# A change to a kernel

A Trainium2 kernel in raw Bass. Each change is traced through the code before it is run; then its result is given, and at the end why.

## The inputs

From the reference program:

~~~python
D_MODEL = 2048
BATCH = 1
SEQ = 256
DEPTH = 1
DEC_BATCH = 8
DEC_SEQ = 4
PAST_LEN = 1024
PAGE_SIZE = 128
HEAD_DIM = 128
A_GROUPS = ((128, 1), (512, 4), (2048, 16))
A_HPG = 2
A_HEADS = A_HPG * len(A_GROUPS)
A_QBLK = 128
B_HEADS = 4
B_BLOCK = 256
B_TOPK = 3
B_QBLK = 128
C_CHUNK = 128
C_GROUPS = 4
C_GROUP_DIM = 128
C_WIDTH = C_GROUPS * C_GROUP_DIM
D_WINDOWS = (2, 4, 8, 16)
D_GROUP_DIM = 128
D_WIDTH = len(D_WINDOWS) * D_GROUP_DIM
D_STATE = max(D_WINDOWS) - 1
D_FF = 5632
CONV_W = 3
REL_BUCKETS = 32
REL_MAX_EXACT = 16
REL_MAX_DIST = 2048
N_BIAS_HEADS = A_HEADS + B_HEADS
N_BRANCH = 4
EPS = 1e-6
NEG = -1e30
A_W = A_HEADS * HEAD_DIM
A_OUT = A_HPG * HEAD_DIM
B_W = B_HEADS * HEAD_DIM
OFF_AQ = 0
OFF_AK = OFF_AQ + A_W
OFF_AV = OFF_AK + A_W
OFF_BQ = OFF_AV + A_W
OFF_BK = OFF_BQ + B_W
OFF_BV = OFF_BK + B_W
OFF_C = OFF_BV + B_W
OFF_D = OFF_C + 2 * C_WIDTH
OFF_G = OFF_D + D_WIDTH
N_IN = OFF_G + N_BRANCH * D_MODEL
~~~

The reference program's inputs, by name, type and shape:

~~~text
x_prompt: float32 [1, 256, 2048]
x_sample: float32 [8, 4, 2048]
cache_win0: float32 [1, 8, 128, 2, 2, 128]
cache_win1: float32 [1, 8, 512, 2, 2, 128]
cache_win2: float32 [1, 8, 1024, 2, 2, 128]
cache_k: float32 [1, 80, 128, 4, 128]
cache_v: float32 [1, 80, 128, 4, 128]
page_table: int32 [8, 8]
state_pool: float32 [1, 8, 15, 512]
state_conv: float32 [1, 8, 2, 11264]
rel_bias_table: float32 [32, 10]
norm_mix_pre: float32 [1, 2048]
w_in: float32 [1, 2048, 13568]
c_ln_g: float32 [1, 512]
c_ws: float32 [1, 4, 128, 128]
c_bs: float32 [1, 4, 128]
d_w: float32 [1, 4, 128, 128]
d_scale: float32 [1, 512]
p_a: float32 [1, 256, 2048]
p_b: float32 [1, 512, 2048]
p_c: float32 [1, 512, 2048]
p_d: float32 [1, 512, 2048]
w_o: float32 [1, 2048, 2048]
norm_mix_post: float32 [1, 2048]
norm_ffn_pre: float32 [1, 2048]
w_up: float32 [1, 2048, 11264]
conv_w: float32 [1, 3, 11264]
conv_b: float32 [1, 11264]
w_down: float32 [1, 5632, 2048]
norm_ffn_post: float32 [1, 2048]
~~~

## The kernel

This version passes the check below. Parts that the changes do not touch are left out, as marked.

~~~python
from contextlib import ExitStack
import numpy as np
import concourse.bass as bass
from concourse import mybir
F32 = mybir.dt.float32
F32R = mybir.dt.float32r
I32 = mybir.dt.int32
ALU = mybir.AluOpType
ACT = mybir.ActivationFunctionType
AX = mybir.AxisListType
P = 128
D_MODEL, KC = 2048, 16
NP_TOK, NB, NT = 256, 8, 4
NS = NB * NT
TOK = NP_TOK + NS
DILATION = (1, 4, 16)
TAPS = 128
A_HEADS, B_HEADS, HPG = 6, 4, 2
N_HEADS = A_HEADS + B_HEADS
PAST, PAGE, NPG = 1024, 128, 8
WIN_LEN = (128, 512, 1024)
BLOCK_KEYS, N_BLOCKS = 256, 4
D_WIN = (2, 4, 8, 16)
HIST = 15
D_FF = 5632
FC = D_FF // P
SCALE = 128.0 ** -0.5
EPS = 1e-6
NEG = -1e30
Q_A, K_A, V_A, Q_B, K_B, V_B, U_C, V_C, X_D, N_MIX = 0, 6, 12, 18, 22, 26, 30, 34, 38, 42
OFF_G = N_MIX * P
O_CHUNK = (0, 2, 6, 10)
P_CHUNKS = (2, 4, 4, 4)
N_O = 14
SEG = 4
UNIT_COLS = 512
N_RAW, N_SPLIT = 4, 2
U_MIX = 44
U_GATE = U_MIX + 4 * 20
U_FFN = U_GATE + 16
XE = HIST + NP_TOK + NB * (HIST + NT)
XS = HIST + NP_TOK
HW = 2 + NP_TOK + NB * (2 + NT)
HS = 2 + NP_TOK
TAIL = 2 + NB * 2
class Count:
    def __init__(self, sem, known, key):
        self.sem, self.known, self.key = sem, known, key
        self.n, self.round = 0, None
    def step(self, name, by=1):
        self.n += by
        self.known[self.key, name] = (self.n, self.round)
        return by
    def begin(self, loop):
        self.start, self.round = self.n, loop
    def end(self, rounds):
        self.known[self.key, "per", self.round] = self.n - self.start
        self.n = self.start + rounds * (self.n - self.start)
        self.round = None
    def at(self, name, i=None, back=0):
        n, loop = self.known.get((self.key, name), (1, None))
        if loop is None:
            return n
        per = self.known.get((self.key, "per", loop), 0)
        n -= back * per
        assert n >= 0, (self.key, name)
        return n if i is None else i * per + n
def constants():
    def bucket(dist):
        n = np.maximum(dist, 0)
        big = 16 + (np.log(np.maximum(n, 1) / 16) / np.log(128.0) * 16).astype(np.int64)
        return np.where(n < 16, n, np.minimum(big, 31))
    def onehot(dist, ok):
        dist, ok = np.broadcast_arrays(np.asarray(dist), np.asarray(ok))
        rows = np.where(ok, bucket(dist), 32)
        return (rows[None] == np.arange(33).reshape((33,) + (1,) * rows.ndim)).astype(np.float32)
# ... lines 77 to 95 left out
    return {"c_prompt": prompt.reshape(33, 4 * 384), "c_sample": sample, "c_ramp": ramp,
            "c_spread": spread, "c_same": same, "c_rank": np.tile(np.arange(1, 5, dtype=np.float32), (16, 1))}
S_PAST, S_W0 = 0, PAST + 3
S_W1, S_W2 = S_W0 + 131, S_W0 + 259
S_CAUSAL = S_W2 + 64
S_SELF = S_CAUSAL + NT * NB * NS
S_ALL = S_SELF + NT * NB * NS
def build(nc, known, d, o, ctx):
    def sem(name):
        return ctx.enter_context(nc.semaphore(name))
    base = (nc.sbuf_base + 63) // 32 * 32
    CH = TOK * 4
    R_XN = base
    R_Z = R_XN + 2 * KC * CH
    R_RAW = R_Z + 49152
    R_SPLIT = R_RAW + N_RAW * 8192
    R_M = R_SPLIT + 2 * N_SPLIT * 8192
    R_VTOK = R_M + N_O * CH
    R_U = R_VTOK + 2 * 1280 * 4 + 256
    R_SMALL = R_M + 2 * KC * CH
    assert R_U + 10240 <= R_SMALL
    def sb(name, shape, dt, at):
        return nc.alloc_sbuf_tensor_at(name, shape, dt, offset=at)
    small = [R_SMALL]
    def keep(name, shape, dt=F32):
        n = 4
        for s in shape[1:]:
            n *= s
        at = small[0]
        small[0] += (n + 31) // 32 * 32
        return sb(name, shape, dt, at)
    xn_hi = sb("xn_hi", [P, KC, TOK], F32R, R_XN)
    xn_lo = sb("xn_lo", [P, KC, TOK], F32R, R_XN + KC * CH)
    Z = sb("Z", [P, N_MIX, TOK], F32, R_Z)
# ... lines 130 to 141 left out
    U = sb("U", [P, N_HEADS, 256], F32, R_U)
# ... lines 143 to 149 left out
    Lp = sb("Lp", [P, 2, 768], F32, R_SPLIT)
    PTp = sb("PTp", [P, 2, 768], F32, R_SPLIT + 6144)
# ... lines 152 to 154 left out
    v_tok = sb("v_tok", [P, 2, 1280], F32, R_VTOK)
    O = sb("O", [P, N_O, TOK], F32, R_M)
    oh_sample = sb("oh_sample", [65, S_ALL], F32, R_RAW)
    oh_r = sb("oh_r", [65, S_ALL], F32R, R_RAW + (S_ALL * 4 + 31) // 32 * 32)
    QA = 176
# ... lines 160 to 187 left out
    H = [sb(f"H{s}", [P, 4, HW], F32, R_M + 4896 * s) for s in range(2)]
# ... lines 189 to 220 left out
    col = keep("col", [P, 16])
# ... lines 222 to 228 left out
    NORM = {"mix_pre": 0, "mix_post": 16, "ffn_pre": 32, "ffn_post": 48, "c_ln": 64, "d_scale": 68}
    ps = nc.alloc_psum_tensor("ps", [P, 8, 512], F32)
    u_dram = nc.dram_tensor("u_dram", [N_HEADS, P, 384], F32)
    x_dram = nc.dram_tensor("x_dram", [P, KC, TOK], F32)
    def view(t, n_part, off, dims):
        a = t[:]
        return bass.AP(a.tensor, a.offset + off, [[a.ap[0][0], n_part]] + dims)
# ... lines 236 to 259 left out
    conv_step = sem("conv_step")
    gelu_done, act_f, act_hi_ready, act_ready = sem("gelu_done"), sem("act_f"), sem("act_hi_ready"), sem("act_ready")
    block = ctx.enter_context(nc.Block())
    def store(e, dst, src):
        n_stored[0] += 16
        e.dma_start(dst, src).then_inc(stored, 16)
    units = []
    for slot in range(HPG):
        for m in range(2):
            units.append(([(Q_A + 2 * g + slot, K_A + 2 * g + slot, 2 * g + slot, 2 * g + slot) for g in range(3)],
                          slot, m))
    for h in range(B_HEADS):
        for m in range(2):
            units.append(([(Q_B + h, K_B + h, A_HEADS + h, A_HEADS + h)], 2 + h, m))
    NU = len(units)
    def unit_no(u0, per, i, j):
        if isinstance(i, int):
            return u0 + per * i + j, (u0 + per * i + j) // N_RAW, j % N_RAW, j % N_SPLIT
        return i * per + (u0 + j), i * (per // N_RAW) + (u0 + j) // N_RAW, j % N_RAW, j % N_SPLIT
    def ffn_unit(i, j):
        if isinstance(i, int) and i == 0:
            return unit_no(U_FFN, 12, 0, j)
        return unit_no(U_FFN - 4, 12, i, j)
    def sample_steps(i, last):
        def name(x):
            return ("last", x) if last else x
        def at(count, x, back=0):
            if not last:
                return count.at(x, i, back=back)
            return count.at(x, NB - 2) if back else count.at(("last", x))
        return name, at
    @block.sync
    def _(sp):
        sp.dma_start(x_nat[:, 0:2, :], d["x_prompt"][0].rearrange("(m p) c -> p m c", p=P)).then_inc(landed["x"], 16)
        sp.dma_start(x_nat[0:NS, 2, :], d["x_sample"].rearrange("n t c -> (n t) c")).then_inc(landed["x"], 16)
        def load(no, src):
            u, _, slot, _ = no
            if not isinstance(u, int) or u >= N_RAW:
                need = u - (N_RAW - 1)
                if not isinstance(need, int):
                    need = sp.snap(sp.to_reg(need))
                    sp.wait_ge(landed["x"], 32)
                sp.wait_ge(lo_ready, need)
            sp.dma_start(w_raw[slot][:, 0:src.shape[1], 0:src.shape[2]], src).then_inc(w_landed[slot], 16)
        def rows(w, r0, k, c0, n=UNIT_COLS):
            return w[bass.ds(r0, k * P), bass.ds(c0, n)].rearrange("(k p) c -> p k c", p=P)
        w_in, w_up, w_down = d["w_in"][0], d["w_up"][0], d["w_down"][0]
        def mix_group(i, h, g):
            for j in range(4):
                load(unit_no(4, 8, i, 4 * h + j), rows(w_in, j * 512, SEG, g * UNIT_COLS))
# ... lines 310 to 314 left out
        for s in range(4):
            sp.wait_ge(u_stored[s], 16 * len(range(s, N_HEADS, 4)))
        sp.dma_start(U[:, :, :], bass.AP(u_dram.ap().tensor, P - 1, [[383, P], [P * 384, N_HEADS], [1, 256]]))\
            .then_inc(landed["u"], 16)
# ... lines 319 to 322 left out
        def store(dst, src):
            n_stored[0] += 16
            sp.dma_start(dst, src).then_inc(stored, 16)
        for m in range(2):
            sp.wait_ge(act.sem, act.at(("k_tok", m)))
            sp.wait_ge(dve.sem, dve.at(("v_tok", m)))
            for g in range(3):
                if g == 0 and m == 0:
# ... lines 331 to 337 left out
        sp.wait_ge(act.sem, act.at(("k_tok", 2)))
        sp.wait_ge(dve.sem, dve.at(("v_tok", 2)))
        for g in range(3):
            L = WIN_LEN[g] + (NT if g == 2 else 0)
# ... lines 342 to 357 left out
        for row, dst, n in ((0, 0, 32), (0, 32, 32), (32, 64, 1)):
            sp.dma_start(oh_sample[dst:dst + n, :], d["c_sample"][row:row + n, :]).then_inc(landed["oh_sample"], 16)
        sp.wait_ge(pe.sem, pe.at(("PV", NU - 1)))
        sp.wait_ge(dve.sem, dve.at(("P", NU - 1)))
        sp.wait_ge(pool.sem, pool.at("z_own"))
        sp.wait_ge(landed["pages"], 16)
        def page_loads(n, cache, half, slot):
            for q in range(4):
                page = sp.value_load(pages[0:1, bass.ds(n * NPG + (4 * half + q), 1)], min_val=0,
                                     max_val=cache.shape[0] - 1)
                sp.dma_start(kv[slot][:, q:q + 1, :], cache[bass.ds(page, 1)].rearrange("a p h e -> p a (h e)"))\
                    .then_inc(kv_landed[slot], 16)
        def window_loads(i, v):
            cols = slice(256 * v, 256 * v + 256)
            sp.dma_start(kv[2][:, :, cols], d["cache_win1"][0, bass.ds(i, 1), :, v]
                         .rearrange("a (p r) h e -> p (a r) (h e)", r=4)).then_inc(win_landed[v][0], 16)
            sp.dma_start(kv[3][0:64, :, cols], d["cache_win2"][0, bass.ds(i, 1), :, v]
                         .rearrange("a (p r) h e -> p (a r) (h e)", r=16)[:, 0:4, :]).then_inc(win_landed[v][1], 16)
            sp.dma_start(win0[:, cols], d["cache_win0"][0, bass.ds(i, 1), :, v].rearrange("a p h e -> p (a h e)"))\
                .then_inc(win_landed[v][2], 16)
        def next_keys(i, half):
            need = i * 8 + (4 * half + 4)
            if not isinstance(i, int):
                need = sp.snap(sp.to_reg(need))
                sp.wait_ge(landed["pages"], 16)
            sp.wait_ge(keys_turned, need)
            page_loads(i + 1, d["cache_k"][0], half, half)
        def sample_loads(i, first, last):
            def used(x):
                return pe.at(x, NB - 2) if last else pe.at(x, i, back=1)
# ... lines 388 to 421 left out
        def up(i):
            for v in range(2):
                for j in range(4):
                    load(ffn_unit(i, 4 * v + j), rows(w_up, j * 512, SEG, i * UNIT_COLS + v * D_FF))
        def down(i):
            for j in range(4):
                load(ffn_unit(i, 8 + j if not (isinstance(i, int) and i == 11) else j),
                     rows(w_down, i * 512 - 512, SEG, j * UNIT_COLS))
# ... lines 430 to 511 left out
        def sample_queries(i):
            if not isinstance(i, int):
                e.wait_ge(pe.sem, pe.at("own_b", i, back=1))
            e.tensor_copy(qs_b[:, :], view(qpad_b, P, i * 64, [[1, 64]])).then_inc(q_put, 1)
            if not isinstance(i, int):
                e.wait_ge(pe.sem, pe.at("s_a", i, back=1))
            e.tensor_copy(qs_a[:, :], view(qpad_a, P, i * QA, [[1, QA]])).then_inc(q_put, 1)
# ... lines 519 to 549 left out
    def _(e):
# ... lines 551 to 570 left out
        def hi(no, k=SEG, n=UNIT_COLS):
            u, r, slot, s = no
            e.wait_ge(w_landed[slot], r * 16 + 16)
            if not isinstance(u, int) or u >= N_SPLIT:
                e.wait_ge(unit_done, u - 1)
            e.activation(w_hi[s][:, 0:k, 0:n], w_raw[slot][:, 0:k, 0:n], ACT.Copy).then_inc(hi_ready, 1)
        def squares(tag, src, sq, q, ready):
            for s, v in ready:
                e.wait_ge(s, v)
            e.activation(sq[:, q], src[:, 4 * q:4 * q + 4, :], ACT.Square).then_inc(act.sem, act.step((tag, "sq", q)))
        def root(tag):
            e.wait_ge(dve.sem, dve.at((tag, "var")))
            e.activation(stat[:, 1, :], stat[:, 0, :], ACT.Sqrt).then_inc(act.sem, act.step((tag, "sd")))
        def norm_hi(tag, src, q):
            e.wait_ge(dve.sem, dve.at((tag, "w", 4 * q + 3)))
            e.activation(xn_hi[:, 4 * q:4 * q + 4, :], src[:, 4 * q:4 * q + 4, :], ACT.Copy)\
                .then_inc(act.sem, act.step((tag, "hi", q)))
        for c in range(1, KC, 2):
            e.wait_ge(pe.sem, pe.at(("xT", c)))
            e.activation(x_T[:, c, :], ps[:, 5, 0:TOK], ACT.Copy).then_inc(act.sem, act.step(("x_T", c)))
        e.wait_ge(dve.sem, dve.at(("x_T", KC - 2)))
        e.wait_ge(act.sem, act.at(("x_T", KC - 1)))
# ... lines 593 to 598 left out
        def bias_rows(h0, h1):
            for h in range(h0, h1):
                e.wait_ge(pe.sem, pe.at(("urow", h)))
                if h >= 4:
                    e.wait_ge(u_stored[h % 4], 16 * (h // 4))
                e.activation(urow[:, h % 4, :], ps[:, 4 + h % 3, 0:384], ACT.Copy)\
                    .then_inc(act.sem, act.step(("urow", h)))
            for h in range(h0, h1):
                e.wait_ge(act.sem, act.at(("urow", h)))
                e.dma_start(u_dram.ap()[h], urow[:, h % 4, :]).then_inc(u_stored[h % 4], 16)
# ... lines 609 to 614 left out
        def z_out(g, side, n, done):
            e.wait_ge(unit_done, done)
            e.activation(Z[:, bass.ds(g * 4, n), :], ps[:, 4 * side:4 * side + n, 0:TOK], ACT.Copy).then_inc(z_copied, 1)
        hi(unit_no(0, 8, 0, 2))
        bias_rows(6, 9)
# ... lines 620 to 640 left out
        for m in range(3):
            n = P if m < 2 else NS
            e.wait_ge(pe.sem, pe.at(("tok", 2 * m)))
            e.activation(k_tok[0:n, m, :], view(ps, n, 0, [[1, 1280]]), ACT.Copy)\
                .then_inc(act.sem, act.step(("k_tok", m)))
        e.wait_ge(dve.sem, dve.at("xc"))
# ... lines 647 to 649 left out
        e.wait_ge(pe.sem, pe.at("ws_T"))
        e.activation(ws_T[:, :, :], view(ps, P, 6 * 512, [[P, 4], [1, P]]), ACT.Copy)\
            .then_inc(act.sem, act.step("ws_T"))
        e.wait_ge(pe.sem, pe.at("xdT"))
        e.activation(xd_rows[0:HIST, 0, :], ps[0:HIST, 7, :], ACT.Copy).then_inc(act.sem, act.step("xd_prompt"))
        e.activation(xd_rows[:, 1, :], ps[0:NS, 3, :], ACT.Copy).then_inc(act.sem, act.step("xd_own"))
        e.wait_ge(landed["x_saved"], 16)
        for c in range(4):
            e.wait_ge(pe.sem, pe.at(("dy", c)))
            e.activation(O[:, 10 + c, :], ps[:, (1, 2, 6, 7)[c], 0:TOK], ACT.Identity,
                         scale=gains[:, NORM["d_scale"] + c:NORM["d_scale"] + c + 1])\
                .then_inc(act.sem, act.step(("od", c)))
        def prompt_out(k):
            groups, oc, m = units[k]
            e.wait_ge(pe.sem, pe.at(("PV", k)))
            e.activation(O[:, oc, m * P:m * P + P], ps[:, 3 * (k % 2), 384:512], ACT.Copy)\
                .then_inc(act.sem, act.step(("O", k)))
        for k, (groups, oc, m) in enumerate(units):
            n = len(groups) * (m + 1) * P
            e.wait_ge(dve.sem, dve.at(("nm", k)))
            e.activation(Lp[:, k % 2, 0:n], Lp[:, k % 2, 0:n], ACT.Exp, bias=col[:, k % 2:k % 2 + 1],
                         accum_out=col[:, 2 + k % 2:3 + k % 2]).then_inc(act.sem, act.step(("E", k)))
            if k:
                prompt_out(k - 1)
            e.wait_ge(pe.sem, pe.at(("PT", k)))
            e.activation(PTp[:, k % 2, 0:n], view(ps, P, 6 * 512, [[1, n]]), ACT.Copy)\
                .then_inc(act.sem, act.step(("pt", k)))
        prompt_out(NU - 1)
        e.wait_ge(dve.sem, dve.at(("P", NU - 1)))
        e.wait_ge(stored, n_stored[1])
        e.activation(own_hi[:, :], v_own[:, 768:1280], ACT.Copy).then_inc(act.sem, act.step("own_hi"))
        def even_keys(n8, q):
            e.wait_ge(keys_turned, n8 + (q + 1))
            e.activation(kt_b[:, 0, :], ps[:, q % 3, :], ACT.Copy).then_inc(keys_even, 1)
        def sample(i, last):
            name, at = sample_steps(i, last)
            for b in (0, 2):
                e.wait_ge(pe.sem, at(pe, ("kTa", b)))
                e.activation(kt_a[:, b, :], ps[:, (8 + b) % 3, :], ACT.Copy).then_inc(act.sem, act.step(name(("kt_a", b))))
            if not last:
                even_keys(i * 8 + 8, 0)
            for half in range(2):
                e.wait_ge(kv_landed[4 + half], i * 64 + 64)
                e.activation(v_hi[half][:, :, :], kv[4 + half][:, :, :], ACT.Copy)\
                    .then_inc(act.sem, act.step(name(("v_hi", half))))
            if not last:
                even_keys(i * 8 + 8, 2)
            e.wait_ge(dve.sem, at(dve, "nm_b"))
            e.activation(L_b[:, :], L_b[:, :], ACT.Exp, bias=col[0:16, 0:1], accum_out=col[0:16, 1:2])\
                .then_inc(act.sem, act.step(name("E_b")))
            e.wait_ge(dve.sem, at(dve, "nm_a"))
            e.activation(L_a[:, :], L_a[:, :], ACT.Exp, bias=col[0:8, 3:4], accum_out=col[0:8, 4:5])\
                .then_inc(act.sem, act.step(name("E_a")))
            if not last:
                even_keys(i * 8 + 8, 4)
            e.wait_ge(pe.sem, at(pe, "ptb"))
            e.activation(pt_b[:, 0:8, 0:16], view(ps, P, 7 * 512, [[16, 8], [1, 16]]), ACT.Copy)\
                .then_inc(act.sem, act.step(name("pt_b0")))
            e.activation(pt_b[0:NS, 8, 0:16], ps[0:NS, 7, 128:144], ACT.Copy)\
# ... lines 709 to 732 left out
        with e.Fori(0, 4) as i:
# ... lines 734 to 746 left out
            e.wait_ge(merged_f, i + 1)
            e.activation(M_hi[:, bass.ds(i * 4, 4), :], acc[:, :, :], ACT.Copy).then_inc(merged_hi, 1)
        e.wait_ge(merged_lo, 4)
        e.dma_start(x1[:, :, :], x_dram.ap()).then_inc(landed["x_back"], 16)
# ... lines 751 to 770 left out
        def h_out(i, s, done):
            e.wait_ge(unit_done, done)
            e.wait_ge(conv_step, i * 24)
            e.wait_ge(tails_put, i * 6)
            e.wait_ge(pool.sem, pool.at(("H0", 1)))
            src = ps[:, 4 * s:4 * s + 4, :]
            e.activation(H[s][:, :, 2:HS], src[:, :, 0:NP_TOK], ACT.Copy).then_inc(h_copied, 1)
            e.activation(view(H[s], P, HS + 2, [[HW, 4], [NT + 2, NB], [1, NT]]),
                         view(ps, P, 2048 * s + NP_TOK, [[512, 4], [NT, NB], [1, NT]]), ACT.Copy).then_inc(h_copied, 1)
        def act_high(i):
            e.wait_ge(act_f, i)
            e.activation(act_hi[:, :, 0:NP_TOK], hc[0][:, :, 0:NP_TOK], ACT.Copy).then_inc(act_hi_ready, 1)
            e.activation(view(act_hi, P, NP_TOK, [[TOK, 4], [NT, NB], [1, NT]]),
                         view(hc[0], P, HS, [[HW, 4], [NT + 2, NB], [1, NT]]), ACT.Copy).then_inc(act_hi_ready, 1)
        def ffn_round(i):
            down = not isinstance(i, int) or i > 0
# ... lines 787 to 833 left out
    def _(e):
        def lo(no, k=SEG, n=UNIT_COLS):
            u, _, slot, s = no
            e.wait_ge(hi_ready, u + 1)
            e.tensor_tensor(w_lo[s][:, 0:k, 0:n], w_raw[slot][:, 0:k, 0:n], w_hi[s][:, 0:k, 0:n].bitcast(F32),
                            ALU.subtract).then_inc(lo_ready, 1)
        def variance(tag, bank, n, name):
            e.wait_ge(pe.sem, pe.at(name))
            e.tensor_scalar(stat[:, 0, :], ps[:, bank, 0:TOK], 1.0 / n, EPS, ALU.mult, ALU.add)\
                .then_inc(dve.sem, dve.step((tag, "var")))
        def rstd(tag):
            e.wait_ge(act.sem, act.at((tag, "sd")))
            e.reciprocal(stat[:, 2, :], stat[:, 1, :]).then_inc(dve.sem, dve.step((tag, "rstd")))
            e.wait_ge(dve.sem, dve.at((tag, "rstd")))
        def scaled(tag, dst, src, q):
            g = NORM[tag]
            for c in range(4 * q, 4 * q + 4):
                e.scalar_tensor_tensor(out=dst[:, c, :], in0=src[:, c, :], scalar=gains[:, g + c:g + c + 1],
                                       in1=stat[:, 2, :], op0=ALU.mult, op1=ALU.mult)\
                    .then_inc(dve.sem, dve.step((tag, "w", c)))
        def norm_lo(tag, src, q):
            e.wait_ge(act.sem, act.at((tag, "hi", q)))
            e.tensor_tensor(xn_lo[:, 4 * q:4 * q + 4, :], src[:, 4 * q:4 * q + 4, :],
                            xn_hi[:, 4 * q:4 * q + 4, :].bitcast(F32), ALU.subtract)\
                .then_inc(dve.sem, dve.step((tag, "lo", q)))
        def norm(tag, dst, src, before):
            for q in (0, 1):
                scaled(tag, dst, src, q)
                before(q)
                norm_lo(tag, dst, q)
            for q in (2, 3):
                scaled(tag, dst, src, q)
            for q in (2, 3):
                norm_lo(tag, dst, q)
# ... lines 868 to 906 left out
        e.scalar_tensor_tensor(out=vn[:, :, :], in0=view(ps, P, 6 * 512, [[0, 4], [1, TOK]]), scalar=-1.0 / 512,
                               in1=Z[:, V_C:X_D, :], op0=ALU.mult, op1=ALU.add).then_inc(dve.sem, dve.step("xc"))
        e.wait_ge(landed["x_saved"], 16)
        for m in range(3):
            e.wait_ge(pe.sem, pe.at(("tok", 2 * m + 1)))
            n = P if m < 2 else NS
            dst = v_tok[:, m, :] if m < 2 else v_own[:, :]
            e.tensor_copy(dst, view(ps, n, 3 * 512, [[1, 1280]])).then_inc(dve.sem, dve.step(("v_tok", m)))
        e.wait_ge(pe.sem, pe.at("vvar"))
        e.tensor_scalar(stat[:, 0, :], ps[:, 7, 0:TOK], 1.0 / 512, EPS, ALU.mult, ALU.add)\
# ... lines 917 to 922 left out
        e.wait_ge(act.sem, act.at("c_sd"))
        e.reciprocal(stat[:, 2, :], stat[:, 1, :]).then_inc(dve.sem, dve.step("c_rstd"))
        e.wait_ge(dve.sem, dve.at("c_rstd"))
        for c in range(4):
            g = NORM["c_ln"] + c
            e.scalar_tensor_tensor(out=vn[:, c, :], in0=vn[:, c, :], scalar=gains[:, g:g + 1], in1=stat[:, 2, :],
                                   op0=ALU.mult, op1=ALU.mult).then_inc(dve.sem, dve.step(("vn", c)))
        for m in range(3):
            n = P if m < 2 else NS
# ... lines 932 to 934 left out
        for g in range(4):
            e.tensor_tensor(wd[:, g, :, :], view(ps, NS, 7 * 512 + 4 * g, [[0, NB], [1, NT]]),
                            view(same, NS, 0, [[1, NB], [0, NT]]), ALU.mult)\
                .then_inc(dve.sem, dve.step(("wd", g)))
        for g in range(4):
            e.tensor_copy(bs_own[:, g, :, :], view(bs, 1, P * g, [[0, NB], [1, NT]]))\
                .then_inc(dve.sem, dve.step(("bs_own", g)))
        for m in range(3):
            e.wait_ge(pe.sem, pe.at(("mix", m)))
            t0, n = m * P, P if m < 2 else NS
            e.tensor_tensor(O[:, 6:10, t0:t0 + n], view(ps, P, (3 + m) * 512, [[n, 4], [1, n]]),
                            Z[:, U_C:V_C, t0:t0 + n], ALU.mult).then_inc(dve.sem, dve.step(("oc", m)))
        e.wait_ge(pool.sem, pool.at("s16"))
        sums = [xe_b, xe_a, xe_b, xe_a]
        for c in range(4):
            e.tensor_tensor(sums[c][:, c, HIST:HIST + 15], sums[c][:, c, HIST:HIST + 15],
                            ramp[:, 16 * c:16 * c + 15], ALU.mult).then_inc(dve.sem, dve.step(("ramp", c)))
        e.wait_ge(dve.sem, dve.at(("ramp", 3)))
        for c in range(4):
            e.scalar_tensor_tensor(out=pooled[:, c, 0:NP_TOK], in0=sums[c][:, c, HIST:XS], scalar=1.0 / D_WIN[c],
                                   in1=Z[:, X_D + c, 0:NP_TOK], op0=ALU.mult, op1=ALU.subtract)\
                .then_inc(dve.sem, dve.step(("pooled0", c)))
            e.scalar_tensor_tensor(out=view(pooled, P, c * TOK + NP_TOK, [[NT, NB], [1, NT]]),
                                   in0=view(sums[c], P, c * XE + XS + HIST, [[HIST + NT, NB], [1, NT]]),
                                   scalar=1.0 / D_WIN[c],
                                   in1=view(Z, P, (X_D + c) * TOK + NP_TOK, [[NT, NB], [1, NT]]),
                                   op0=ALU.mult, op1=ALU.subtract).then_inc(dve.sem, dve.step(("pooled", c)))
        def logits(k):
            groups, oc, m = units[k]
            ng, nk, h0 = len(groups), (m + 1) * P, groups[0][3]
            n = ng * nk
            e.wait_ge(pe.sem, pe.at(("S", k)))
            if k >= 2:
                e.wait_ge(pe.sem, pe.at(("PT", k - 2)))
            e.scalar_tensor_tensor(out=view(Lp, P, 768 * (k % 2), [[nk, ng], [1, nk]]),
                                   in0=view(ps, P, 1536 * (k % 2), [[512, ng], [1, nk]]), scalar=SCALE,
                                   in1=view(U, P, h0 * 256 + 256 - nk, [[512, ng], [1, nk]]),
                                   op0=ALU.mult, op1=ALU.add).then_inc(dve.sem, dve.step(("L", k)))
            e.wait_ge(dve.sem, dve.at(("L", k)))
            e.tensor_reduce(col[:, k % 2:k % 2 + 1], Lp[:, k % 2, 0:n], AX.X, ALU.max, negate=True)\
                .then_inc(dve.sem, dve.step(("nm", k)))
        def normalise(k):
            groups, oc, m = units[k]
            n = len(groups) * (m + 1) * P
            e.wait_ge(act.sem, act.at(("E", k)))
            e.reciprocal(col[:, 4 + k % 2:5 + k % 2], col[:, 2 + k % 2:3 + k % 2])\
                .then_inc(dve.sem, dve.step(("rs", k)))
            e.wait_ge(dve.sem, dve.at(("rs", k)))
            e.tensor_scalar(Lp[:, k % 2, 0:n], Lp[:, k % 2, 0:n], col[:, 4 + k % 2:5 + k % 2], None, ALU.mult)\
                .then_inc(dve.sem, dve.step(("P", k)))
        e.wait_ge(landed["u"], 16)
        logits(0)
        for k in range(NU):
            if k + 1 < NU:
                logits(k + 1)
            normalise(k)
        for k in range(2):
            e.wait_ge(pe.sem, pe.at(("bias_b", k)))
            e.tensor_copy(bias_b[:, 512 * k:512 * k + 512], ps[0:16, k, :]).then_inc(dve.sem, dve.step(("bias_b", k)))
        e.wait_ge(pe.sem, pe.at("bias_a"))
        e.tensor_copy(bias_a[:, 0:320], ps[0:8, 2, 0:320]).then_inc(dve.sem, dve.step("bias_past"))
        for g in range(3):
            e.tensor_copy(view(bias_a, 8, 320 + 32 * g, [[96, NB], [1, NS]]),
                          view(ps, 8, (3 * 512, 4 * 512, 4 * 512 + 256)[g], [[NS, NB], [1, NS]]))\
                .then_inc(dve.sem, dve.step(("bias_own", g)))
        e.tensor_copy(bias_b[:, PAST:PAST + NB * NS], ps[0:16, 5, 0:NB * NS]).then_inc(dve.sem, dve.step("bias"))
        e.wait_ge(dve.sem, dve.at("bias"))
        e.wait_ge(pool.sem, pool.at("pt_a0"))
        e.wait_ge(act.sem, act.at("own_hi"))
        e.tensor_tensor(own_lo[:, :], v_own[:, 768:1280], own_hi[:, :].bitcast(F32), ALU.subtract)\
            .then_inc(dve.sem, dve.step("own_lo"))
        def odd_keys(n8, q):
            e.wait_ge(keys_turned, n8 + (q + 1))
            e.tensor_copy(kt_b[:, 1, :], ps[:, q % 3, :]).then_inc(keys_odd, 1)
        def sample(i, last):
            name, at = sample_steps(i, last)
            def window_keys(b):
                n = 512 if b == 1 else 256
                e.wait_ge(pe.sem, at(pe, ("kTa", b)))
                e.tensor_copy(kt_a[:, b, 0:n], ps[:, (8 + b) % 3, 0:n]).then_inc(dve.sem, dve.step(name(("kt_a", b))))
            def then(ins, x):
                ins.then_inc(dve.sem, dve.step(name(x)))
                e.wait_ge(dve.sem, at(dve, x))
# ... lines 1018 to 1020 left out
            e.tensor_reduce(col[0:16, 6:10], view(ps, 16, 4 * 512, [[BLOCK_KEYS, N_BLOCKS], [1, BLOCK_KEYS]]),
                            AX.X, ALU.add).then_inc(dve.sem, dve.step(name("blocks")))
            e.scalar_tensor_tensor(out=L_b[:, 0:PAST], in0=view(ps, 16, 4 * 512, [[1, PAST]]), scalar=SCALE,
                                   in1=bias_b[:, 0:PAST], op0=ALU.mult, op1=ALU.add)\
# ... lines 1025 to 1039 left out
            then(e.tensor_tensor(L_b[:, 0:PAST], L_b[:, 0:PAST],
                                 view(col, 16, 12, [[1, N_BLOCKS], [0, BLOCK_KEYS]]), ALU.add), "masked")
            e.tensor_reduce(col[0:16, 0:1], L_b[:, :], AX.X, ALU.max, negate=True).then_inc(dve.sem, dve.step(name("nm_b")))
            e.wait_ge(pe.sem, at(pe, "s_a"))
            e.scalar_tensor_tensor(out=L_a[:, 0:320], in0=ps[0:8, 6, 0:320], scalar=SCALE, in1=bias_a[:, 0:320],
                                   op0=ALU.mult, op1=ALU.add).then_inc(dve.sem, dve.step(name("L_a0")))
            then(e.scalar_tensor_tensor(out=L_a[:, 320:416], in0=ps[0:8, 6, 320:416], scalar=SCALE,
                                        in1=view(bias_a, 8, i * 96 + 320, [[1, 96]]),
# ... lines 1048 to 1056 left out
            def values_lo(half):
                e.wait_ge(act.sem, at(act, ("v_hi", half)))
                e.tensor_tensor(v_lo[half][:, :, :], kv[4 + half][:, :, :], v_hi[half][:, :, :].bitcast(F32),
                                ALU.subtract).then_inc(dve.sem, dve.step(name(("v_lo", half))))
# ... lines 1061 to 1068 left out
            e.wait_ge(act.sem, at(act, "E_a"))
            e.reciprocal(col[0:8, 5:6], col[0:8, 4:5]).then_inc(dve.sem, dve.step(name("rs_a")))
            if not last:
                odd_keys(i * 8 + 8, 7)
# ... lines 1073 to 1103 left out
        with e.Fori(0, 4) as i:
            def merge(b):
# ... lines 1106 to 1109 left out
                dst = tmp if b else acc
                e.tensor_tensor(dst[:, :, :], ps[:, 4:8, 0:TOK], sig[:, :, :], ALU.mult).then_inc(p_used, 1)
                if b:
                    e.wait_ge(p_used, i * 4 + (b + 1))
# ... lines 1114 to 1149 left out
        def conv_pair(i, s, k):
# ... lines 1151 to 1154 left out
            for tap in range(3):
                for c in (k, k + 1):
# ... lines 1157 to 1159 left out
                    if tap == 0:
                        e.tensor_scalar(dst, src, w[0], w[3], ALU.mult, ALU.add).then_inc(conv_step, 1)
                    else:
                        e.wait_ge(conv_step, i * 24 + (base + 2 * (tap - 1) + (c - k) + 1))
                        e.scalar_tensor_tensor(out=dst, in0=src, scalar=w[tap], in1=dst, op0=ALU.mult, op1=ALU.add)\
                            .then_inc(conv_step, 1)
        def product(i):
            e.wait_ge(gelu_done, i)
            e.wait_ge(conv_step, i * 24)
            e.tensor_tensor(hc[0][:, :, 0:HW - 2], hc[0][:, :, 0:HW - 2], hc[1][:, :, 0:HW - 2], ALU.mult)\
                .then_inc(act_f, 1)
        def act_low(i):
            e.wait_ge(act_hi_ready, i * 2)
            e.tensor_tensor(act_lo[:, :, 0:NP_TOK], hc[0][:, :, 0:NP_TOK], act_hi[:, :, 0:NP_TOK].bitcast(F32),
                            ALU.subtract).then_inc(act_ready, 1)
            lo_own = view(act_lo, P, NP_TOK, [[TOK, 4], [NT, NB], [1, NT]])
            hi_own = act_hi[:, :, NP_TOK:TOK].rearrange("p c (n t) -> p c n t", t=NT).bitcast(F32)
            e.tensor_tensor(lo_own, view(hc[0], P, HS, [[HW, 4], [NT + 2, NB], [1, NT]]), hi_own,
                            ALU.subtract).then_inc(act_ready, 1)
        def y_add(i, j, no):
            e.wait_ge(unit_done, no[0] + 1)
            e.wait_ge(y_added, i * 4 + (j - 0))
            e.tensor_tensor(m_T[:, 4 * j:4 * j + 4, :], ps[:, 4 * (j % 2):4 * (j % 2) + 4, 0:TOK],
                            m_T[:, 4 * j:4 * j + 4, :], ALU.add).then_inc(y_added, 1)
# ... lines 1184 to 1248 left out
    def _(e):
        def turn(dst, src, n):
            return e.transpose(dst, src, ident[0:n, 0:n])
        def sums(tag, sq, q, bank):
            e.wait_ge(act.sem, act.at((tag, "sq", q)))
            for k in range(4):
                mm = e.matmul(ps[:, bank, 0:TOK], ones[:, :], sq[:, q, k, :], start=q == 0 and k == 0,
                              stop=q == 3 and k == 3)
            mm.then_inc(pe.sem, pe.step((tag, "ss", q)))
        def unit(no, x_hi, x_lo, k0, side, first, last, k=SEG, n=4):
            u, _, _, s = no
            e.wait_ge(lo_ready, u + 1)
            for r in range(k):
                for c in range(n):
                    dst = ps[:, 4 * side + c, 0:TOK]
                    cols = slice(c * P, c * P + P)
                    e.matmul(dst, w_hi[s][:, r, cols], x_hi[:, k0 + r, :], start=first and r == 0, stop=False)
                    e.matmul(dst, w_hi[s][:, r, cols], x_lo[:, k0 + r, :], start=False, stop=False)
                    mm = e.matmul(dst, w_lo[s][:, r, cols], x_hi[:, k0 + r, :], start=False,
                                  stop=last and r == k - 1)
            mm.then_inc(unit_done, 1)
# ... lines 1270 to 1279 left out
        def bias_rows(h0, h1):
            for h in range(h0, h1):
                if h >= 3:
                    e.wait_ge(act.sem, act.at(("urow", h - 3)))
                e.matmul(ps[:, 4 + h % 3, 0:384], tabx[:, h, :], oh_prompt[:, h // 2 if h < A_HEADS else 3, :],
                         start=True, stop=True).then_inc(pe.sem, pe.step(("urow", h)))
        e.wait_ge(landed["nrow"], 16 * 6)
        turn(ps[:, 6, 0:72], nrow[:, :], 72).then_inc(pe.sem, pe.step("nrowT"))
        for q in range(4):
            sums("mix_pre", sq_a, q, 7)
# ... lines 1290 to 1298 left out
        def group(nos, side, n=4):
            for j, no in enumerate(nos):
                unit(no, xn_hi, xn_lo, 4 * j, side, j == 0, j == 3, n=n)
# ... lines 1302 to 1337 left out
        e.wait_ge(dve.sem, dve.at("c_var"))
        e.wait_ge(dve.sem, dve.at(("v_tok", 2)))
        for c in range(4):
            turn(ps[0:HIST, 7, c * P:c * P + P], Z[:, X_D + c, NP_TOK - HIST:NP_TOK], P)
# ... lines 1342 to 1350 left out
        for m in range(3):
            n = P if m < 2 else NS
            for c in range(4):
                mm = turn(ps[0:n, m, c * P:c * P + P], vn[:, c, m * P:m * P + n], P)
            mm.then_inc(pe.sem, pe.step(("vnT", m)))
        e.wait_ge(landed["small"], 16 * 5)
        e.wait_ge(pool.sem, pool.at("ws_T"))
        e.wait_ge(act.sem, act.at("xd_own"))
        e.matmul(ps[0:NS, 7, 0:16], spread[:, :], ws_T[0:NT, :, 0:NT], start=True, stop=True)\
            .then_inc(pe.sem, pe.step("wrep"))
        for m in range(3):
            n = P if m < 2 else NS
            e.wait_ge(dve.sem, dve.at(("vc", m)))
            if m == 2:
                e.wait_ge(dve.sem, dve.at(("bs_own", 3)))
            bias = view(bs, 1, 0, [[1, 512]]) if m < 2 else view(bs_own, 1, 0, [[1, 128]])
            e.matmul(ps[:, 3 + m, 0:4 * n], ones[0:1, :], bias, start=True, stop=False, skip_group_check=True)
            for g in range(4):
                w = ws_T[:, g, :] if m < 2 else view(wd, NS, g * NS, [[1, NS]])
                mm = e.matmul(ps[:, 3 + m, g * n:g * n + n], vc_tok[0:n, m, g * P:g * P + P], w,
                              start=False, stop=g == 3, skip_group_check=True)
            mm.then_inc(pe.sem, pe.step(("mix", m)))
        e.wait_ge(landed["dw"], 16)
        for c in range(4):
            e.wait_ge(dve.sem, dve.at(("pooled", c)))
            e.matmul(ps[:, (1, 2, 6, 7)[c], 0:TOK], dw[:, c, :], pooled[:, c, :], start=True, stop=True)\
                .then_inc(pe.sem, pe.step(("dy", c)))
        def logits(k):
            groups, oc, m = units[k]
            if k >= 2:
                e.wait_ge(act.sem, act.at(("O", k - 2)))
            for g, (qc, kc, _, _) in enumerate(groups):
                mm = e.matmul(ps[:, 3 * (k % 2) + g, 0:(m + 1) * P], Z[:, qc, m * P:m * P + P],
                              Z[:, kc, 0:(m + 1) * P], start=True, stop=True)
            mm.then_inc(pe.sem, pe.step(("S", k)))
        e.wait_ge(act.sem, act.at(("od", 3)))
        e.wait_ge(dve.sem, dve.at(("oc", 2)))
        logits(0)
        for k, (groups, oc, m) in enumerate(units):
            if k + 1 < NU:
                logits(k + 1)
            blocks = [(g, b) for g in range(len(groups)) for b in range(m + 1)]
            e.wait_ge(dve.sem, dve.at(("P", k)))
            if k:
                e.wait_ge(act.sem, act.at(("pt", k - 1)))
            for n, _ in enumerate(blocks):
                mm = turn(view(ps, P, 6 * 512 + n * P, [[1, P]]), Lp[:, k % 2, n * P:n * P + P], P)
            mm.then_inc(pe.sem, pe.step(("PT", k)))
            e.wait_ge(act.sem, act.at(("pt", k)))
            for n, (g, b) in enumerate(blocks):
                v = groups[g][2]
                mm = e.matmul(ps[:, 3 * (k % 2), 384:512], v_tok[:, b, v * P:v * P + P],
                              PTp[:, k % 2, n * P:n * P + P], start=n == 0, stop=n == len(blocks) - 1)
            mm.then_inc(pe.sem, pe.step(("PV", k)))
        e.wait_ge(pool.sem, pool.at("oh_r"))
        e.wait_ge(dve.sem, dve.at("tabr"))
        e.wait_ge(act.sem, act.at(("O", NU - 1)))
        def head_rows(h0, nh, t=None):
            return view(tabr_t, 65, t * 40 + h0 * 4, [[1, 4 * nh]]) if t is not None \
                else view(tabr_all, 65, h0 * 4, [[1, 4 * nh]])
        def biased(dst, h0, nh, off, n, step):
            for t in range(NT):
                mm = e.matmul(dst, head_rows(h0, nh, t), oh_r[:, off + step * t:off + step * t + n],
                              start=t == 0, stop=t == NT - 1)
            return mm
        for k in range(2):
            biased(ps[0:16, k, :], A_HEADS, 4, S_PAST + 3 + 512 * k, 512, -1).then_inc(pe.sem, pe.step(("bias_b", k)))
        biased(ps[0:8, 2, 0:128], 0, 2, S_W0 + 3, 128, -1)
        e.matmul(ps[0:8, 2, 128:256], head_rows(2, 2), oh_r[:, S_W1:S_W1 + 128], start=True, stop=True)
        e.matmul(ps[0:8, 2, 256:320], head_rows(4, 2), oh_r[:, S_W2:S_W2 + 64], start=True, stop=True)
        biased(ps[0:8, 3, 0:256], 0, 2, S_CAUSAL, 256, 256)
        biased(ps[0:8, 4, 0:256], 2, 2, S_SELF, 256, 256)
        biased(ps[0:8, 4, 256:512], 4, 2, S_SELF, 256, 256)
        biased(ps[0:16, 5, 0:256], A_HEADS, 4, S_CAUSAL, 256, 256).then_inc(pe.sem, pe.step("bias_a"))
        e.wait_ge(dve.sem, dve.at("bias"))
        def turn_keys(n, q, at):
            half, h = q // 4, q % 4
            if h == 0:
                e.wait_ge(kv_landed[half], n * 64 + 64)
            if q >= 3:
                e.wait_ge(keys_even if q % 2 else keys_odd, n * 4 + ((q - 3) // 2 + 1))
            elif at is not None:
                k = dve if q % 2 == 0 else act
                e.wait_ge(k.sem, at(k, ("kt_a", q + 1)))
            for pg in range(4):
                mm = turn(ps[:, q % 3, pg * P:pg * P + P], kv[half][:, pg, h * P:h * P + P], P)
            mm.then_inc(keys_turned, 1)
        def scores(n, q, at):
            half, h = q // 4, q % 4
            e.wait_ge(keys_odd if q % 2 else keys_even, n * 4 + (q // 2 + 1))
            if q == 0:
                e.wait_ge(q_put, n * 2 + 1)
                if at is not None:
                    e.wait_ge(dve.sem, at(dve, "L_b0"))
            e.matmul(ps[0:16, 4 + half, :], qs_b[:, 16 * h:16 * h + 16], kt_b[:, q % 2, :],
                     start=h == 0, stop=h == 3).then_inc(scored, 1)
        def keys(n, q0, q1, at):
            for q in range(q0, q1):
                turn_keys(n, q, at)
                if q:
                    scores(n, q - 1, at)
        def sample(i, last):
# ... lines 1453 to 1509 left out
            def value(x):
                return x if isinstance(x, int) else e.snap(e.to_reg(x))
# ... lines 1512 to 1514 left out
            for pg in range(8):
                turn(ps[:, 7, 16 * pg:16 * pg + 16], L_b[:, pg * P:pg * P + P], 16)
            turn(ps[0:NS, 7, 128:144], L_b[:, PAST:PAST + NS], 16).then_inc(pe.sem, pe.step(name("ptb")))
            if not last:
                keys(nxt, 6, 8, at)
# ... lines 1520 to 1601 left out
        def ffn_round(i):
            fixed = isinstance(i, int)
            for s in range(2):
                if not fixed or i > 0:
                    e.wait_ge(h_copied, i * 4 - 2 + 2 * s)
                    e.wait_ge(y_added, i * 4 - 1 + s)
                for j in range(4):
                    if fixed and i == 0 and s == 0:
                        e.wait_ge(dve.sem, dve.at(("ffn_pre", "lo", j)))
                    unit(ffn_unit(i, 4 * s + j), xn_hi, xn_lo, 4 * j, s, j == 0, j == 3)
            if not fixed or i > 0:
                down(i, 8)
        def down(i, j0):
            e.wait_ge(act_ready, i * 2)
            for j in range(4):
                if j < 2:
                    e.wait_ge(h_copied, i * 4 + (2 * j + 2) if j0 else 44)
                else:
                    e.wait_ge(y_added, i * 4 + (j - 1))
                unit(ffn_unit(i, j0 + j), act_hi, act_lo, 0, j % 2, True, True)
# ... lines 1622 to 1649 left out
_INS = ["x_prompt", "x_sample", "cache_win0", "cache_win1", "cache_win2", "cache_k", "cache_v", "page_table",
# ... lines 1651 to 1653 left out
_OUTS = [(1, 256, 2048), (8, 4, 2048), (1, 1, 128, 2, 2, 128), (1, 1, 256, 2, 2, 128), (1, 1, 256, 2, 2, 128),
# ... lines 1655 to 1657 left out
def kernel(**inputs):
# ... lines 1659 to 1663 left out
    for _ in range(2):
        nc = bacc.Bacc("TRN2", target_bir_lowering=False, num_devices=1, dynamic_dma_scratch_size=2048)
        d = {n: nc.dram_tensor(f"in_{n}", a.shape, mybir.dt.from_np(a.dtype), kind="ExternalInput").ap()
             for n, a in arrays.items()}
        o = [nc.dram_tensor(f"out_{i}", s, F32, kind="ExternalOutput").ap() for i, s in enumerate(_OUTS)]
# ... lines 1669 to 1673 left out
~~~

## The check

Each version is built for the chip and then run in the instruction-level simulator with its race detector on. The run must end, and the outputs must be finite and agree with the reference within bounds. A version can fail by a data race, a semaphore race, a deadlock, NaN or inf, wrong values, a read of memory that it has not written, or a refusal by the build. The simulator fills memory that was never written with NaN and refuses most reads of bytes that still belong to an earlier tile.

## Change 1, to the kernel above

~~~diff
--- before.py
+++ after.py
@@ -272,6 +272,13 @@
         for m in range(2):
             units.append(([(Q_B + h, K_B + h, A_HEADS + h, A_HEADS + h)], 2 + h, m))
     NU = len(units)
+    NA = NU - 2 * B_HEADS
+    def room(k):
+        if k < NA:
+            return 3 * (k % 2), 768 * (k % 2), k % 3, 6 * 512
+        return (k - NA) % 6, 256 * (k % 3), k % 3, (6 + k % 2) * 512
+    def ahead(k):
+        return min(k + (2 if k >= NA - 1 else 1), NU - 1)
     def unit_no(u0, per, i, j):
         if isinstance(i, int):
             return u0 + per * i + j, (u0 + per * i + j) // N_RAW, j % N_RAW, j % N_SPLIT
@@ -662,18 +669,27 @@
         def prompt_out(k):
             groups, oc, m = units[k]
             e.wait_ge(pe.sem, pe.at(("PV", k)))
-            e.activation(O[:, oc, m * P:m * P + P], ps[:, 3 * (k % 2), 384:512], ACT.Copy)\
+            e.activation(O[:, oc, m * P:m * P + P], ps[:, room(k)[0], 384:512], ACT.Copy)\
                 .then_inc(act.sem, act.step(("O", k)))
+        def exponentials(k):
+            _, lp, c, _ = room(k)
+            n = len(units[k][0]) * (units[k][2] + 1) * P
+            e.wait_ge(dve.sem, dve.at(("nm", k)))
+            e.activation(view(Lp, P, lp, [[1, n]]), view(Lp, P, lp, [[1, n]]), ACT.Exp, bias=col[:, c:c + 1],
+                         accum_out=col[:, 3 + c:4 + c]).then_inc(act.sem, act.step(("E", k)))
+        exponentials(0)
         for k, (groups, oc, m) in enumerate(units):
+            _, lp, _, at = room(k)
             n = len(groups) * (m + 1) * P
-            e.wait_ge(dve.sem, dve.at(("nm", k)))
-            e.activation(Lp[:, k % 2, 0:n], Lp[:, k % 2, 0:n], ACT.Exp, bias=col[:, k % 2:k % 2 + 1],
-                         accum_out=col[:, 2 + k % 2:3 + k % 2]).then_inc(act.sem, act.step(("E", k)))
+            if k >= NA - 1 and k + 1 < NU:
+                exponentials(k + 1)
             if k:
                 prompt_out(k - 1)
             e.wait_ge(pe.sem, pe.at(("PT", k)))
-            e.activation(PTp[:, k % 2, 0:n], view(ps, P, 6 * 512, [[1, n]]), ACT.Copy)\
+            e.activation(view(PTp, P, lp, [[1, n]]), view(ps, P, at, [[1, n]]), ACT.Copy)\
                 .then_inc(act.sem, act.step(("pt", k)))
+            if k < NA - 1:
+                exponentials(k + 1)
         prompt_out(NU - 1)
         e.wait_ge(dve.sem, dve.at(("P", NU - 1)))
         e.wait_ge(stored, n_stored[1])
@@ -961,32 +977,33 @@
                                    op0=ALU.mult, op1=ALU.subtract).then_inc(dve.sem, dve.step(("pooled", c)))
         def logits(k):
             groups, oc, m = units[k]
+            bank, lp, c, _ = room(k)
             ng, nk, h0 = len(groups), (m + 1) * P, groups[0][3]
             n = ng * nk
             e.wait_ge(pe.sem, pe.at(("S", k)))
             if k >= 2:
-                e.wait_ge(pe.sem, pe.at(("PT", k - 2)))
-            e.scalar_tensor_tensor(out=view(Lp, P, 768 * (k % 2), [[nk, ng], [1, nk]]),
-                                   in0=view(ps, P, 1536 * (k % 2), [[512, ng], [1, nk]]), scalar=SCALE,
+                e.wait_ge(pe.sem, pe.at(("PT", k - 2 if k < NA else max(NA - 2, k - 3))))
+            e.scalar_tensor_tensor(out=view(Lp, P, lp, [[nk, ng], [1, nk]]),
+                                   in0=view(ps, P, 512 * bank, [[512, ng], [1, nk]]), scalar=SCALE,
                                    in1=view(U, P, h0 * 256 + 256 - nk, [[512, ng], [1, nk]]),
                                    op0=ALU.mult, op1=ALU.add).then_inc(dve.sem, dve.step(("L", k)))
             e.wait_ge(dve.sem, dve.at(("L", k)))
-            e.tensor_reduce(col[:, k % 2:k % 2 + 1], Lp[:, k % 2, 0:n], AX.X, ALU.max, negate=True)\
+            e.tensor_reduce(col[:, c:c + 1], view(Lp, P, lp, [[1, n]]), AX.X, ALU.max, negate=True)\
                 .then_inc(dve.sem, dve.step(("nm", k)))
         def normalise(k):
             groups, oc, m = units[k]
+            _, lp, c, _ = room(k)
             n = len(groups) * (m + 1) * P
             e.wait_ge(act.sem, act.at(("E", k)))
-            e.reciprocal(col[:, 4 + k % 2:5 + k % 2], col[:, 2 + k % 2:3 + k % 2])\
-                .then_inc(dve.sem, dve.step(("rs", k)))
+            e.reciprocal(col[:, 6 + c:7 + c], col[:, 3 + c:4 + c]).then_inc(dve.sem, dve.step(("rs", k)))
             e.wait_ge(dve.sem, dve.at(("rs", k)))
-            e.tensor_scalar(Lp[:, k % 2, 0:n], Lp[:, k % 2, 0:n], col[:, 4 + k % 2:5 + k % 2], None, ALU.mult)\
+            e.tensor_scalar(view(Lp, P, lp, [[1, n]]), view(Lp, P, lp, [[1, n]]), col[:, 6 + c:7 + c], None, ALU.mult)\
                 .then_inc(dve.sem, dve.step(("P", k)))
         e.wait_ge(landed["u"], 16)
         logits(0)
         for k in range(NU):
-            if k + 1 < NU:
-                logits(k + 1)
+            for j in range(ahead(k - 1) + 1 if k else 1, ahead(k) + 1):
+                logits(j)
             normalise(k)
         for k in range(2):
             e.wait_ge(pe.sem, pe.at(("bias_b", k)))
@@ -1378,29 +1395,30 @@
         def logits(k):
             groups, oc, m = units[k]
             if k >= 2:
-                e.wait_ge(act.sem, act.at(("O", k - 2)))
+                e.wait_ge(act.sem, act.at(("O", k - 2 if k < NA else max(NA - 2, k - 4))))
             for g, (qc, kc, _, _) in enumerate(groups):
-                mm = e.matmul(ps[:, 3 * (k % 2) + g, 0:(m + 1) * P], Z[:, qc, m * P:m * P + P],
+                mm = e.matmul(ps[:, room(k)[0] + g, 0:(m + 1) * P], Z[:, qc, m * P:m * P + P],
                               Z[:, kc, 0:(m + 1) * P], start=True, stop=True)
             mm.then_inc(pe.sem, pe.step(("S", k)))
         e.wait_ge(act.sem, act.at(("od", 3)))
         e.wait_ge(dve.sem, dve.at(("oc", 2)))
         logits(0)
         for k, (groups, oc, m) in enumerate(units):
-            if k + 1 < NU:
-                logits(k + 1)
+            bank, lp, _, at = room(k)
+            for j in range(ahead(k - 1) + 1 if k else 1, ahead(k) + 1):
+                logits(j)
             blocks = [(g, b) for g in range(len(groups)) for b in range(m + 1)]
             e.wait_ge(dve.sem, dve.at(("P", k)))
             if k:
-                e.wait_ge(act.sem, act.at(("pt", k - 1)))
+                e.wait_ge(act.sem, act.at(("pt", k - 1 if k < NA else max(NA - 1, k - 2))))
             for n, _ in enumerate(blocks):
-                mm = turn(view(ps, P, 6 * 512 + n * P, [[1, P]]), Lp[:, k % 2, n * P:n * P + P], P)
+                mm = turn(view(ps, P, at + n * P, [[1, P]]), view(Lp, P, lp + n * P, [[1, P]]), P)
             mm.then_inc(pe.sem, pe.step(("PT", k)))
             e.wait_ge(act.sem, act.at(("pt", k)))
             for n, (g, b) in enumerate(blocks):
                 v = groups[g][2]
-                mm = e.matmul(ps[:, 3 * (k % 2), 384:512], v_tok[:, b, v * P:v * P + P],
-                              PTp[:, k % 2, n * P:n * P + P], start=n == 0, stop=n == len(blocks) - 1)
+                mm = e.matmul(ps[:, bank, 384:512], v_tok[:, b, v * P:v * P + P],
+                              view(PTp, P, lp + n * P, [[1, P]]), start=n == 0, stop=n == len(blocks) - 1)
             mm.then_inc(pe.sem, pe.step(("PV", k)))
         e.wait_ge(pool.sem, pool.at("oh_r"))
         e.wait_ge(dve.sem, dve.at("tabr"))
~~~

### Trace

1. The hunks in order.
 - Shared helpers: `NA`, `room(k)` (PSUM bank, Lp/PTp column offset, `col` index, transpose offset) and `ahead(k)`.
 - ACT: `prompt_out` takes its bank from `room`. The Exp moves into `exponentials(k)`, called once before the loop, then at the top of a trip for k >= NA-1 or at its end for k < NA-1. PTp is addressed by `view`.
 - DVE: `logits` and `normalise` use `room`. The PT wait changes for k >= NA. The loop runs `logits(j)` up to `ahead(k)`.
 - PE: `logits` waits on a different O. The transposes wait on a different pt and may write bank 6 or 7. PV uses `bank`. The loop uses `ahead`.

2. Numbers. `HPG` = 2 with two m gives units 0..3 of three groups. `B_HEADS` = 4 with two m gives units 4..11 of one group. So NU = 12 and NA = 12 - 8 = 4.
 - `room(0..3)`: banks 0, 3, 0, 3; Lp offsets 0, 768, 0, 768; c = 0, 1, 2, 0; transposes at 6*512.
 - `room(4..11)`: banks 0, 1, 2, 3, 4, 5, 0, 1; offsets 256, 512, 0, 256, 512, 0, 256, 512; c = 1, 2, 0, ...; transposes in bank 6 for even k and bank 7 for odd k.

3. Does `ahead` call each unit's logits once? ahead(0) = 1, ahead(1) = 2, ahead(2) = 3, ahead(3) = 5, ahead(4) = 6, ..., ahead(9) = 11, ahead(10) = 11. Trip 0 runs 1, trip 1 runs 2, trip 2 runs 3, trip 3 runs 4 and 5, trip 4 runs 6, and trip 9 runs 11. Trips 10 and 11 have empty ranges (12 to 12). Each unit comes exactly once, identically on PE and DVE.

4. PSUM reuse by PE `logits`. Is a bank overwritten before its reader ends?
 - Units 4, 5 and 6 wait on O(2) (max(2,0), max(2,1), max(2,2)) and write banks 0, 1, 2, which unit 2 held. O(2) follows PV(2), which follows P(2) and so the DVE read of S(2).
 - Unit 7 waits on O(3) for bank 3. Unit 8 waits on O(4) and unit 9 on O(5) for banks 4 and 5, later than unit 3's last read.
 - Unit 10 waits on O(6) for bank 0, after O(4). Unit 11 waits on O(7) for bank 1.
 The places are protected. Whether those waits can be met is a separate question.

5. Transposes. Unit 3 writes 6 * 128 = 768 columns, spanning banks 6 and 7. Unit 4 waits on pt(3) and unit 5 on max(3,3) = pt(3), so both banks have been read. Unit 6 waits on pt(4) before bank 6, and unit 7 on pt(5) before bank 7. `max(NA - 1, k - 2)` closes this.

6. Lp and PTp. DVE `logits(4)` writes Lp 256..383, inside unit 2's 0..383, and waits on PT(2), the last reader. `logits(5)` writes 512..767 after the same PT(2). `logits(6)` writes 0..127 after PT(3), and `logits(7)` writes 256..511 after PT(4). The PTp write for k follows `prompt_out(k - 1)`, which waits on PV(k-1), so earlier PV reads are over. Unit 3 at 768..1535 overlaps none of the later slots.

7. `col`. Indices are c 0..2, 3..5 and 6..8 of 16 columns. `logits(3)` rewrites column 0 only after PT(1), long after E(0). Column 3 is rewritten by E(3), which waits on nm(3), issued on DVE after rs(0) was waited for. `logits(4)` writes column 1, last read by E(1), also behind PT(2). No clash.

8. Can every wait be met? ACT's queue, written out:
 - before the loop: E0;
 - k=0: pt0, E1;
 - k=1: O0, pt1, E2;
 - k=2: O1, pt2, E3 (2 < NA-1 = 3);
 - k=3: the branch `if k >= NA - 1 and k + 1 < NU` runs E4 first, then `prompt_out(2)` gives O2, then pt3.
 The early trips run against PE: S0, S1, PT0, PV0; S2 (waits on O0), PT1, PV1; S3 (waits on O1), PT2, PV2. For S2, O0 needs PV0 and sits ahead of pt1, and E1 before it needs only nm1 from S1. For S3, O1 needs PV1 and stands behind E2, which needs nm2 from S2, already issued. Trips 0 to 2 go through.

9. Trip 3 is where the order changes. Which comes first, E4 or O2?
 - ACT: `exponentials(4)` executes `e.wait_ge(dve.sem, dve.at(("nm", 4)))`. O2 stands behind it in the same stream.
 - DVE: nm4 is incremented in `logits(4)`, behind `e.wait_ge(pe.sem, pe.at(("S", 4)))`.
 - PE: S4 is incremented by `logits(4)`, behind `e.wait_ge(act.sem, act.at(("O", max(NA - 2, k - 4))))`, which for k = 4 is O(max(2, 0)) = O(2).
 - ACT: O2 is incremented by `prompt_out(2)`, called in trip 3 after E4.
 The ring is ACT E4 -> DVE nm4 -> PE S4 -> ACT O2, which follows E4.

10. Could another increment release it? `act.sem` is a running count of ACT's own steps. `Count.step` gives O2 a value one above E4's, so E3 leaves the count two short. `dve.sem` stops the same way: DVE finishes `normalise(2)` (P2), then blocks in `logits(4)` on S4, and `normalise(3)` comes only after `logits(5)`. PE blocks in `logits(4)` before PT3. The Trainium skill describes ScalarE's queue as strict FIFO, and a wait in an engine's stream holds what follows, so O2 cannot overtake E4. The former code had E3 then O2 in trip 3 with E4 only in trip 4, so this ring is new.

11. Is the ring dependent on timing? No: each edge is a program-order edge or a semaphore value with a single source. Later trips would have slack (E5 needs S5, which waits on O2; E8 needs S8, which waits on O4, already out in trip 5), so only the boundary at unit 4 is tight. It is met on every run.

12. Operand legality. `view` offsets into Lp, PTp and ps stay in range (Lp at most 768+768 = 1536 columns; ps at 7*512+256). Partition starts are unchanged and the engines are the same. Nothing here points to a build refusal or an earlier race.

13. Weighing. The slot, bank and column reuse is ordered. The one fault is the cycle of step 9, certain on every schedule and reached before any output of the B heads. ACT, DVE and PE are expected to stop in trip 3 with SP waiting on `PV` and `P` of the last unit. The forecast is a deadlock.

Verdict before the run: it deadlocks (chance of passing: 2 in 100).

### Result

The version deadlocked.

~~~text
DeadlockException: Deadlock detected!
simulate(): machine quiescent with 26 timeline(s) still parked — deadlock:
  core 0 I-2226: parked on SemWait { wait: SyncWait { sync_type: semaphore, id: 102, ant_name: Some("dve_done"), wait_mode: sem_ge_imm, wait_value: Some(95), wait_reg: None }, receive_overhead_ns: 8 }
  core 0 I-3154: parked on SemWait { wait: SyncWait { sync_type: semaphore, id: 100, ant_name: Some("pe_done"), wait_mode: sem_ge_imm, wait_value: Some(65), wait_reg: None }, receive_overhead_ns: 11 }
[cut]
~~~

## Trying a fix

Step 9 found this ring. Of the uncut lines, `dve_done` >= 95 fits ACT's wait for nm4 in `exponentials(4)`, and `pe_done` >= 65 fits DVE's for S4. PE's wait for O2 is likely among the cut lines. O2 has to precede E4; moving both thresholds by one supplies that.

~~~diff
--- before.py
+++ after.py
@@ -682,5 +682,5 @@
             _, lp, _, at = room(k)
             n = len(groups) * (m + 1) * P
-            if k >= NA - 1 and k + 1 < NU:
+            if k >= NA and k + 1 < NU:
                 exponentials(k + 1)
             if k:
@@ -689,5 +689,5 @@
             e.activation(view(PTp, P, lp, [[1, n]]), view(ps, P, at, [[1, n]]), ACT.Copy)\
                 .then_inc(act.sem, act.step(("pt", k)))
-            if k < NA - 1:
+            if k < NA:
                 exponentials(k + 1)
         prompt_out(NU - 1)
~~~

ACT's trip 3 becomes O2, pt3, E4, so S4 and S5 get O2 and `normalise(3)` can feed PT3 before E4 is needed. Trip 4 starts with E5, whose S5 needs only O2; later trips keep the change's order. Each exponential is still issued once. Slots, banks and columns keep their waits, since pt3 still follows PV2. The remaining risk is a hidden fault in left-out lines or in the reuse after the loop. Chance of passing: 93 in 100.

The patched version passed the check.

The run confirms that the patch cures the fault: the deadlock is gone and no second one showed (the patched version was not run on a chip). Both thresholds moved together, so E4 is still issued once. Given up is only E4's place ahead of O2 and pt3; from trip 4 on the change's look-ahead stays. The printed code shows no other place with this ring.

## Why change 1 failed

The deciding rule comes from the code: a wait must not stand ahead of the increment it depends on, through other engines, in the same stream. Before change 1, unit 4's exponential came a trip after O2, which protected the boundary. The Trainium skill ("Debugging Trainium Hangs") lists unsatisfiable semaphore waits as a cause of hangs. The cycle uses no timing, so a chip would hang too (not run).

The trace in hindsight. The forecast was right. Step 9 decided it, and step 10's count holds as well. The passing run of the patched version supports steps 4 to 7 on bank, Lp, PTp and `col` reuse, because it differs from the failing version only in where ACT issues E4. It also bears out step 11's remark on later trips, since from trip 4 it still runs E(k+1) before O(k-1). Step 13's remark on where SP stands was partly a guess, since many SP lines are left out. The trace named no second fault, and the run showed none.

To carry over. When a software pipeline is deepened on several engines, write out each engine's issue order at the trip where the depth changes. Check that no wait moved earlier depends, through the other engines, on an increment that now stands behind it in the same stream.
